# A change to a kernel

A Trainium2 kernel in raw Bass. Each change is traced through the code before it is run; then its result is given, and at the end why.

## The inputs

From the reference program:

~~~python
D_MODEL = 1024
BATCH = 1
SEQ = 256
DEPTH = 2
GDN_HEADS = 8
GDN_DK = 128
GDN_DV = 128
GDN_QK = GDN_HEADS * GDN_DK
GDN_WIDTH = GDN_HEADS * GDN_DV
GDN_CONV_CH = 2 * GDN_QK + GDN_WIDTH
CONV_WIDTH = 5
CHUNK = 64
DIFF_HEADS = 8
DIFF_DH = 64
DIFF_DV = 2 * DIFF_DH
DIFF_QK = DIFF_HEADS * 2 * DIFF_DH
DIFF_WIDTH = DIFF_HEADS * DIFF_DV
Q_BLOCK = 128
ROPE_THETA = 500000.0
ROPE_DIM = DIFF_DH // 4
EPS = 1e-6
_SEG = (GDN_QK, GDN_QK, GDN_WIDTH, 4 * GDN_HEADS, GDN_WIDTH,
        DIFF_QK, DIFF_QK, DIFF_WIDTH, DIFF_WIDTH, D_MODEL, D_MODEL)
N_IN = sum(_SEG)
SPLIT_IDX = tuple(sum(_SEG[:i + 1]) for i in range(len(_SEG) - 1))
DEPTH_2 = 1
MIX_WIDTH = D_MODEL
POOL_WIDTH = MIX_WIDTH // 2
POOL_WINDOWS = (2, 4, 8, 16)
N_POOL_GROUPS = len(POOL_WINDOWS)
POOL_GROUP_DIM = POOL_WIDTH // N_POOL_GROUPS
ATTN_WIDTH = MIX_WIDTH - POOL_WIDTH
HEAD_DIM = 64
N_ATTN_HEADS = ATTN_WIDTH // HEAD_DIM
DILATED_BRANCHES = ((128, 1), (512, 4), (2048, 16))
ATTN_BLOCK = 128
def setup_inputs(seed=0):
    out = dict(first_inputs(seed))
    for name, value in second_inputs(seed + 1).items():
        if name != "x":
            out[name + "_2"] = value
    return out
def setup_inputs(seed=0):
    import zlib
    import numpy as np
    out = dict(_drawn_inputs(seed))
    spreads = {}
    factors = {'diff_subln_w': 3.834,
     'b_router_2': 2.678,
     'b_gate_up_2': 8.0,
     'b_down_2': 8.0,
     'g_ple_2': 7.592}
    for name, (base, spread) in spreads.items():
        noise = np.random.default_rng([zlib.crc32(name.encode()), seed]).standard_normal(out[name].shape)
        drawn = base * np.exp(spread * noise) if base else spread * noise
        out[name] = __import__('jax').numpy.asarray(drawn.astype(out[name].dtype))
    for name, factor in factors.items():
        out[name] = (out[name] * factor).astype(out[name].dtype)
    return out
~~~

## The kernel

This version passes the check below. Parts that the changes do not touch are left out, as marked.

~~~python
import math
from contextlib import ExitStack
import numpy as np
import concourse.bass as bass
from concourse import mybir
F32 = mybir.dt.float32
I32 = mybir.dt.int32
ALU = mybir.AluOpType
ACT = mybir.ActivationFunctionType
AXX = mybir.AxisListType.X
P = 128
S = 256
NT = S // P
D = 1024
KC = D // P
DEPTH = 2
H = 8
PAIRS = 4
NB = 512
CH = 3 * D
CB = CH // P
TAPS = 5
PAD = TAPS // 2
AB = 3 * D
# ... lines 25 to 28 left out
BASE = 16
# ... lines 30 to 38 left out
ROPE_HALF = 8
NEG = -1e30
DIFF_SCALE = 64 ** -0.5
C_ID, C_TRI, C_STRICT, C_IOTA, C_LVL = 0, 128, 384, 512, 640
# ... lines 43 to 45 left out
C_MISC = C_ID16 + BASE
C_N = C_MISC + 12
V_NORM, V_MIX, V_FFN, V_PLE, V_FIN, V_POOL, V_N = 0, 16, 24, 32, 40, 48, 52
# ... lines 49 to 52 left out
def shape_constants():
# ... lines 54 to 94 left out
    return {"c_main": c, "c_band": band.reshape(S, 4 * S), "c_count": count.astype(np.float32), "c_bucket": oh}
def block_kernel(nc, a, out):
    ctx = ExitStack()
    with ctx:
        def sb(name, shape, dt=F32):
            return ctx.enter_context(nc.sbuf_tensor(name, shape, dt))
        sems = {}
        def s(name):
            if name not in sems:
# ... lines 104 to 112 stand in the diff
        def await_once(eng, signal):
            for name, signals in ONCE.items():
                if signal in signals:
                    eng.wait_ge(s(name), signals.index(signal) + 1)
# ... lines 117 to 121 left out
            def do(self, ins):
                self.n += 1
                ins.then_inc(self.sem, 1)
            def fence(self, but=0):
                self.eng.wait_ge(self.sem, self.base + self.n - but)
            def link(self, ins):
                self.do(ins)
                self.fence()
# ... lines 130 to 142 left out
        hT = sb("hT", [P, KC, S])
        c_main = sb("c_main_sb", [P, C_N])
        ident = c_main[:, C_ID:C_ID + P]
# ... lines 146 to 156 left out
        vec = sb("vec", [P, V_N])
        conv_wT = sb("conv_wT", [P, DEPTH * TAPS * CB])
# ... lines 159 to 163 left out
        lam_s, neg_lam = small[:, 28:32], small[:, 32:34]
        st_d, rs_d = small[:, 34:36], small[:, 36:38]
        cosb = sb("cosb", [P, NT, ROPE_HALF])
        sinb = sb("sinb", [P, NT, ROPE_HALF])
        wab = sb("wab", [P, DEPTH * KC * 4 * H])
        ab = sb("ab", [P, 4, NT, H])
        ab_t = sb("ab_t", [P, 3, 2, NT, H])
# ... lines 171 to 173 left out
        ea = sb("ea", [P, 2, H])
        R_GDN, R_SUB, R_ALOG, R_DT, R_LAM, R_N = 0, 128, 256, 272, 288, 544
        rows = sb("rows", [P, DEPTH * R_N])
        rounds_i = sb("rounds_i", [P, 1], I32)
        rel = sb("rel", [33, H])
        pos_i = sb("pos_i", [P, NT], I32)
        scratch = nc.dram_tensor("bias_scratch", (H, P, NB), F32).ap()
# ... lines 181 to 194 left out
        def wk(n, k=1):
            return view(W0 + int(n * NB), int(k * NB))
# ... lines 197 to 218 left out
            return bass.AP(one.tensor, one.offset, dims)
        Lc, Uc = (wk(10 + n).rearrange("p (d k c) -> p d k c", d=2, c=BASE) for n in range(2))
        Bc = [wk(n).rearrange("p (d k c) -> p d k c", d=2, c=BASE) for n in (12, 20)]
        tc = wk(21).rearrange("p (d k c) -> p d k c", d=2, c=BASE)
# ... lines 223 to 228 stand in the diff
        T_f, V_f = wk(2), wk(3)
        T, V = units(T_f), units(V_f)
        Lv = [units(wk(4 + q)) for q in range(TOP)]
        vbeta, kk2, us, wSt, qsoh = (units(wk(n)) for n in (7, 8, 9, 14, 15))
# ... lines 233 to 235 left out
        qkTh = wk(16)
# ... lines 237 to 268 left out
        gatesT = view(8672, 256)
# ... lines 270 to 280 left out
        pb = [ctx.enter_context(nc.psum_tensor(f"bank{n}", [P, NB], F32)) for n in range(8)]
        block = ctx.enter_context(nc.Block())
        LAYER_TILES, seen = [], [0] * SLOTS
        for pos in range(26):
# ... lines 285 to 305 left out
        def tile_read(l, pos):
# ... lines 307 to 310 left out
            if pos < 16:
                return "z_ps", l * 8 + 2 * (pos - 11)
            if pos < 24:
                return "merge_ps1", l * 8 + pos - 15
            return "xo_ps", l * 4 + pos - 21
        lay = "(k p) n -> p k n"
        @block.sync
        def _(sp):
# ... lines 319 to 336 stand in the diff
                    sp.wait_ge(s(read[slot][0]), read[slot][1])
                load(dst, src, f"w_in_slot{slot}")
                read[slot] = reader
            for l in range(DEPTH):
                for pos in range(26):
# ... lines 342 to 351 stand in the diff
                        sp.wait_ge(s("rows_stored"), 16 * (l + 1))
                        for rows_of, dst, name in ((0, E_all, "g_rows_in"), (4 * H, LT_all, "b_rows_in")):
                            load(dst.rearrange("p h u c -> p (h u c)"),
                                 rows_scratch[rows_of:rows_of + 4 * H, :].rearrange("(o r) c -> o (r c)", o=1).broadcast_to([P, 4 * H * P]), name)
                    if l == 0 and pos == 6:
                        sp.wait_ge(s("bias_rows"), H)
                        for h0, h1 in ((0, 5), (5, H)):
                            load(scratch[h0:h1].rearrange("h p n -> p h n"),
# ... lines 360 to 369 left out
            sp.wait_ge(s("x_added"), 4 * DEPTH)
# ... lines 371 to 375 left out
            for t in range(NT):
                src = bass.AP(scratch.tensor, 255 - t * P, [[NB - 1, P], [P * NB, H], [1, S]])
# ... lines 378 to 381 left out
            def expert(e, i, slots=range(6)):
                for j in slots:
                    if i is None and j in read:
                        sp.wait_ge(s(read[j][0]), read[j][1])
                    if j < 4:
                        src = gate_up_src[ds(e * D + j * 256, 256), :].rearrange("(p k) n -> p (k n)", k=2)
                    else:
                        src = down_src[ds(e * D + (j - 4) * 512, 512), :].rearrange("(p k) n -> p (k n)", k=4)
# ... lines 390 to 398 left out
            await_once(sp, "pooled")
# ... lines 400 to 424 left out
        def _(pe):
            def w_wait(l, pos):
# ... lines 427 to 429 left out
            def transpose16(src, n, ready=None, bank=0):
                for t in range(NT):
                    if ready:
                        pe.wait_ge(s(ready[0]), ready[1] + t * ready[2])
                    for kp in range(4):
                        for kk in range(2):
                            last = pe.transpose(pb[bank + kp][:, (2 * kk + t) * P:(2 * kk + t + 1) * P], src(t, 2 * kp + kk), ident)
                        if t == NT - 1:
                            last.then_inc(s("tr_ps"), 1)
                pe.wait_ge(s("tr_act"), 2 * (n + 1))
                pe.wait_ge(s("tr_dve"), 2 * (n + 1))
            def product(dst, lhs, w, n_k=KC):
                for k in range(n_k):
                    mm = pe.matmul(dst, lhs(k), w(k), start=(k == 0), stop=(k == n_k - 1))
                return mm
# ... lines 445 to 466 stand in the diff
                    if u >= 4:
                        pe.wait_ge(s("qkv_sb"), l * 12 + u - 3)
                    for b in range(2):
                        c = (2 * (u % 2) + b) * P
# ... lines 471 to 496 stand in the diff
                def norm_sums(i):
                    pe.wait_ge(s("qk_sq"), l * 8 + i + 1)
                    if i >= 2:
# ... lines 500 to 675 left out
                for g in range(2):
# ... lines 677 to 681 left out
                    for kind in range(2):
                        w = w_wait(l, 18 + 4 * g + kind)
                        src = (yaT, ybT)[kind]
# ... lines 685 to 690 left out
                for u in range(4):
                    t, g = divmod(u, 2)
                    w = w_wait(l, 24 + g)
                    product(pb[u][:, :], lambda k: mT[:, k, t * P:(t + 1) * P], lambda k: w[:, k, :]).then_inc(s("xo_ps"), 1)
# ... lines 695 to 752 left out
            def pooling():
# ... lines 754 to 759 left out
                mm.then_inc(once("pool_ps"), 1)
            def pool_mixing():
                await_once(pe, "pooled")
# ... lines 763 to 765 left out
                mm.then_inc(once("pmix_ps"), 1)
            def mix_out(u, parts):
                t, g = divmod(u, 2)
                slot = MIX_SLOTS[4 + g]
                if parts[0] == 0:
                    await_once(pe, "pmixed")
# ... lines 772 to 825 left out
            mm.then_inc(once("logits_ps"), 1)
            await_once(pe, "mask_sb")
# ... lines 828 to 831 left out
            pe.matmul(pb[1][:, 2 * NE:3 * NE], ones[:, :], msk[:, 1, :], start=False, stop=True).then_inc(once("rank_ps"), 1)
            await_once(pe, "gates_sb")
            for t in range(NT):
                mm = pe.transpose(pb[2][0:NE, t * P:(t + 1) * P], gates[:, t, :], ident)
            mm.then_inc(once("gatesT_ps"), 1)
            await_once(pe, "gatesT")
# ... lines 838 to 912 left out
            mm.then_inc(once("pT_ps"), 1)
            await_once(pe, "pT_sb")
# ... lines 915 to 917 left out
            for t in range(NT):
                for g in range(2):
                    if t == 0:
                        pe.wait_ge(s(f"w_in_slot{g}"), 16 * (LOADED[g] + 1 + n_items))
                    product(pb[2 * g + t][:, :], lambda k: hT[:, k, t * P:(t + 1) * P], lambda k: slot_w(g)[:, k, :]).then_inc(s("ple_ps"), 1)
# ... lines 923 to 925 left out
        def _(act):
# ... lines 927 to 930 left out
            def copies16(n, scale, bank=0):
                for j, kp in enumerate((0, 2)):
                    act.wait_ge(s("tr_ps"), 4 * n + kp + 1)
                    for kk in range(2):
                        k = 2 * kp + kk
                        dst, sc = scale(k)
                        last = act.activation(dst, pb[bank + kp][:, kk * S:(kk + 1) * S], ACT.Copy, scale=sc)
                    last.then_inc(s("tr_act"), 1)
# ... lines 939 to 945 left out
            def ss_rstd(steps):
                steps.link(act.activation(rstd, ss, ACT.Ln, bias=eps, scale=1.0 / D))
                act.activation(rstd, rstd, ACT.Exp, scale=-0.5).then_inc(s("rstd"), 1)
            def hT_with(at):
                return lambda k: (hT[:, k, :], vec[:, at(k)])
            for l in range(DEPTH):
# ... lines 952 to 964 stand in the diff
            for t in range(NT):
                act.wait_ge(s("x_in"), 16 * (t + 1))
                square_sum(t)
            await_once(act, "ones_set")
            for l in range(DEPTH):
                hb = l * H
# ... lines 971 to 996 stand in the diff
                        act.wait_ge(s("silu_sb"), l * 12 + u - 1)
                    act.activation(sgm[u % 2], conv_o[u % 2], ACT.Sigmoid).then_inc(s("sgm_sb"), 1)
                def unit_squares(i):
# ... lines 1000 to 1003 left out
                def unit_rnorms(i):
# ... lines 1005 to 1009 left out
                    act.activation(qk_rn[i % 2], qk_rn[i % 2], ACT.Exp, scale=-0.5).then_inc(s("qk_rn"), 1)
                def decay_exp(n):
                    for u in range(4):
                        c = n + u * H
                        last = act.activation(E_all[:, n, u, :], E_all[:, n, u, :], ACT.Relu, bias=gcum[:, c:c + 1], scale=-1.0)
                    last.then_inc(s("gd_diff"), 1)
                    act.wait_ge(s("gd_diff"), hb + n + 1)
                    act.activation(E_all[:, n], E_all[:, n], ACT.Exp, scale=-1.0).then_inc(s("gd_ex"), 1)
                for u in range(12):
                    if l == 0 and u in (7, 8):
# ... lines 1020 to 1025 stand in the diff
                unit_squares(1)
                sigmoid_unit(11)
                act.preload_act_table_set("natural_log_exp_and_others")
                act.wait_ge(s("gcum_cp"), l + 1)
                act.activation(eg[:, :], gcum[:, :], ACT.Exp)
                act.activation(gend[:, :], gend[:, :], ACT.Exp).then_inc(s("gcum_sb"), 1)
# ... lines 1032 to 1046 left out
                def level_copy(n, q):
                    act.wait_ge(s("gd_v_ps"), (hb + n) * TOP + q + 1)
                    act.activation(V, units(pb[V_BANK[q]][:, :]), ACT.Copy).then_inc(s("gd_vcopy"), 1)
                def uw_copies(n):
                    act.wait_ge(s("gd_uw_ps"), hb + n + 1)
                    act.activation(wT, units(pb[7][:, 0:2 * P]), ACT.Copy).then_inc(s("gd_uw_sb"), 1)
                    act.activation(us, units(pb[2][:, :]), ACT.Copy).then_inc(s("gd_uw_sb"), 1)
                def state_copy(n):
                    act.wait_ge(s("gd_s_ps"), hb + n + 1)
                    act.activation(St, units(pb[7][:, 2 * P:4 * P]), ACT.Copy).then_inc(s("gd_s_sb"), 1)
                def query_state(n):
                    act.wait_ge(s("gd_ws_ps"), hb + n + 1)
                    for d in range(2):
                        c = n + (1 + d) * H
                        last = act.activation(qs[:, d, :], pb[2][:, (2 + d) * P:(3 + d) * P], ACT.Copy, scale=eg[:, c:c + 1])
                    last.then_inc(s("gd_qs"), 1)
                def chunk_rstd(n):
# ... lines 1064 to 1068 left out
                    act.activation(rs_o, rs_o, ACT.Exp, scale=-0.5).then_inc(s("gd_rs"), 1)
                def attention_squares(n):
                    act.wait_ge(s("at_o_ps"), hb + n + 1)
                    for t in range(NT):
                        last = act.activation(pm[:, 0, t, 0:P], pb[5][:, t * P:(t + 1) * P], ACT.Square, accum_out=st_d[:, t:t + 1])
                    last.then_inc(s("at_ss"), 1)
                def attention_rstd(n):
                    act.wait_ge(s("at_ss"), hb + n + 1)
                    in_head.link(act.activation(rs_d, st_d, ACT.Ln, bias=eps, scale=1.0 / P))
                    act.activation(rs_d, rs_d, ACT.Exp, scale=-0.5).then_inc(s("at_rs"), 1)
                def attention_qkT(n):
                    act.wait_ge(s("at_qkT_ps"), hb + n + 1)
                    act.activation(qkTh, pb[4][:, :], ACT.Copy).then_inc(s("at_qkT"), 1)
                def attention_exps(n):
                    act.wait_ge(s("at_max"), hb + n + 1)
                    for m in range(2):
                        for t in range(NT):
                            i = 2 * m + t
                            last = act.activation(pm[:, m, t, :], pb[5 + m][:, t * S:(t + 1) * S], ACT.Exp,
                                                  bias=nmx[:, i:i + 1], scale=DIFF_SCALE, accum_out=ssum[:, i:i + 1])
                    last.then_inc(s("at_exp"), 1)
# ... lines 1090 to 1095 left out
                def z_last():
                    in_head.fence()
                    act.activation(mz, mz, ACT.Exp, scale=-1.0).then_inc(s("z_exp"), 1)
                for n in range(H):
# ... lines 1100 to 1120 left out
                    act.activation(aT, units(pb[4][:, :]), ACT.Copy).then_inc(s("at_pT"), 1)
# ... lines 1122 to 1130 left out
                def gate_exps(g, t):
# ... lines 1132 to 1138 left out
                    for m in range(2):
                        last = act.activation(mg[2 * t + m], mg[2 * t + m], ACT.Exp, scale=-1.0)
                    last.then_inc(s("merge_exp"), 1)
# ... lines 1142 to 1148 left out
                for t in range(NT):
                    act.wait_ge(s("x_added"), 4 * l + 2 * (t + 1))
                    square_sum(t)
            me.start(0)
            await_once(act, "mix_gain")
# ... lines 1154 to 1162 left out
            for t in range(NT):
                act.activation(r12[:, t:t + 1], rstd2[:, t:t + 1], ACT.Copy, scale=rstd[:, t:t + 1]).then_inc(s("r12"), 1)
            act.wait_ge(s("r12"), NT)
            def z2_copy(i):
                act.wait_ge(s("z2_ps"), i + 1)
                act.activation(z2[:, (i // 2 + 1) % 4, 0, :], pb[i % 4][:, :], ACT.Copy, scale=r12[:, 0:1]).then_inc(s("z2_sb_act"), 1)
            def pair_qk(i):
# ... lines 1170 to 1172 left out
                act.activation(qkT2, pb[4][:, :], ACT.Copy).then_inc(s("at_qkT"), 1)
            def pair_exps(i):
                act.wait_ge(s("at_max"), DEPTH * H + i + 1)
                for j in range(4):
                    p_j = p2[i % 2][:, j * S:(j + 1) * S]
                    last = act.activation(p_j, p_j, ACT.Exp, bias=nmx[:, j:j + 1])
                last.then_inc(s("at_exp"), 1)
            def pair_aT(i):
# ... lines 1181 to 1183 left out
                for m in range(2):
                    last = act.activation(aT2[:, 4 * m:4 * m + 4, :], units(pb[(7, 0)[m]][:, :]), ACT.Copy)
                last.then_inc(s("at_pT"), 1)
            def pair_oT(i):
                act.wait_ge(s("at_qkT_ps"), DEPTH * H + PAIRS + i + 1)
                act.activation(mixT[:, 4 + i, :], pb[4][:, 0:S], ACT.Copy).then_inc(s("at_qkT"), 1)
# ... lines 1190 to 1198 left out
            await_once(act, "pool_ps")
            act.activation(pooledT[:, 0:NB], pb[2][:, :], ACT.Copy)
            act.activation(pooledT[:, NB:2 * NB], pb[3][:, :], ACT.Copy).then_inc(once("pooled"), 1)
            await_once(act, "pmix_ps")
            for g in range(4):
                last = act.activation(mixT[:, g, :], pb[2 + g // 2][:, (g % 2) * S:(g % 2 + 1) * S], ACT.Copy,
                                      scale=vec[:, V_POOL + g:V_POOL + g + 1])
            last.then_inc(once("pmixed"), 1)
# ... lines 1207 to 1218 left out
            await_once(act, "top_neg")
            for t in range(NT):
                last = act.activation(gates[:, t, :], logits[:, t, :], ACT.Exp, bias=rt[:, t:t + 1])
            last.then_inc(once("gate_exp"), 1)
            await_once(act, "gatesT_ps")
            act.activation(gatesT[0:NE, :], pb[2][0:NE, 0:2 * P], ACT.Copy).then_inc(once("gatesT"), 1)
            def gathered(n):
                act.wait_ge(s("gather_ps"), n)
                act.activation(Xs, pb[3][:, :], ACT.Copy).then_inc(s("X_sb"), 1)
            def turned(n):
                act.wait_ge(s("XT_ps"), n)
                act.activation(XT, pb[3][:, :].rearrange("p (c h t) -> p c h t", c=4, h=2), ACT.Copy).then_inc(s("XT_sb"), 1)
# ... lines 1231 to 1236 left out
            with act.Fori(0, n_items) as i:
# ... lines 1238 to 1242 left out
                act.activation(ysb, pb[2][:, :], ACT.Copy).then_inc(s("y_sb"), 1)
            act.preload_act_table_set("natural_log_exp_and_others")
            await_once(act, "pT_ps")
            act.activation(pT, pb[3][:, :].rearrange("p (k t) -> p k t", k=2), ACT.Copy).then_inc(once("pT_sb"), 1)
            copies16(10, lambda k: (hT[:, k, :], vec[:, V_PLE + k:V_PLE + k + 1]))
            row_rstd(me, xn3, "x_moe")
            def last_rstd(t):
# ... lines 1250 to 1252 left out
                act.activation(rstd[:, t:t + 1], rstd[:, t:t + 1], ACT.Exp, scale=-0.5).then_inc(s("rstd"), 1)
            for u in range(4):
# ... lines 1255 to 1257 left out
                act.activation(pl[u], pl[u], ACT.Exp, scale=-1.0).then_inc(s("ple_exp"), 1)
# ... lines 1259 to 1262 left out
        def _(dve):
# ... lines 1264 to 1269 left out
            def copies16(n, scale, bank=0):
                for kp in (1, 3):
                    dve.wait_ge(s("tr_ps"), 4 * n + kp + 1)
                    for kk in range(2):
                        dst, sc = scale(2 * kp + kk)
                        src = pb[bank + kp][:, kk * S:(kk + 1) * S]
                        last = dve.tensor_copy(dst, src) if sc is None else dve.tensor_scalar(dst, src, sc, None, ALU.mult)
                    last.then_inc(s("tr_dve"), 1)
            def normed(dst, n, row, signal):
                dve.wait_ge(s("rstd"), n)
                for t in range(NT):
                    dve.scalar_tensor_tensor(dst[:, t, :], x[:, t, :], rstd[:, t:t + 1], row, ALU.mult, ALU.mult).then_inc(s(signal), 1)
            me.do(dve.memset(small[:, :], EPS))
            me.do(dve.memset(ones[:, :], 1.0))
            me.do(dve.memset(rel[32:33, :], 1.0))
            me.fence()
            me.link(dve.memset(one1, 1.0))
# ... lines 1287 to 1293 stand in the diff
                me.link(dve.tensor_tensor(ang, cosb[:, :, 0:1].broadcast_to([P, NT, ROPE_HALF]),
                                          inv_freq.unsqueeze(1).broadcast_to([P, NT, ROPE_HALF]), ALU.mult))
                MAGIC = 1.5 * 2.0 ** 23
                TWO_PI = (6.28125, 0.00193500518798828125, 2 * math.pi - 6.28125 - 0.00193500518798828125)
                for dst, quarter in ((sinb, 0.0), (cosb, 0.25)):
                    me.link(dve.tensor_scalar(turn, ang, 1.0 / (2 * math.pi), quarter, ALU.mult, ALU.add))
                    me.link(dve.tensor_scalar(turn, turn, MAGIC, None, ALU.add))
                    me.link(dve.tensor_scalar(turn, turn, MAGIC, None, ALU.subtract))
                    me.link(dve.scalar_tensor_tensor(dst[:, :, :], turn, -TWO_PI[0], ang, ALU.mult, ALU.add))
                    me.link(dve.scalar_tensor_tensor(dst[:, :, :], turn, -TWO_PI[1], dst[:, :, :], ALU.mult, ALU.add))
                    me.link(dve.scalar_tensor_tensor(dst[:, :, :], turn, -TWO_PI[2], dst[:, :, :], ALU.mult, ALU.add))
                    if quarter:
                        me.link(dve.tensor_scalar(dst[:, :, :], dst[:, :, :], math.pi / 2, None, ALU.add))
# ... lines 1307 to 1313 stand in the diff
                    me.link(dve.tensor_tensor(lam_p[:, 0:128].rearrange("p (a c) -> p a c", a=2), lp[:, :, 0, :], lp[:, :, 1, :], ALU.mult))
                    me.link(dve.tensor_reduce(lam_s[:, 2 * l:2 * l + 2], lam_p[:, 0:128].rearrange("p (a c) -> p a c", a=2), AXX, ALU.add))
                    sub = rows[:, l * R_N + R_SUB:l * R_N + R_SUB + P]
                    me.link(dve.tensor_scalar(sub, sub, one_lam[:, l:l + 1], None, ALU.mult))
                dve.tensor_scalar(lam_s, lam_s, 1.0, None, ALU.mult).then_inc(once("lam_sums"), 1)
            def lambda_ends():
                await_once(dve, "lam_exp")
                lam2 = lam_s.rearrange("p (l a) -> p l a", a=2)
# ... lines 1322 to 1325 left out
            for l in range(DEPTH):
                hb = l * H
                copies16(4 * l, lambda k: (hT[:, k, :], vec[:, l * KC + V_NORM + k:l * KC + V_NORM + k + 1]), 4)
                dve.wait_ge(s("rstd"), l + 1)
                for t in range(NT):
# ... lines 1331 to 1356 stand in the diff
                                      rr.unsqueeze(1).broadcast_to([P, 2, S]), ALU.mult).then_inc(s("qkv_sb"), 1)
                def conv_unit(u):
                    dve.wait_ge(s("qkv_sb"), l * 12 + u + 1)
                    if u >= 2:
                        dve.wait_ge(s("silu_sb"), l * 12 + u - 1)
                    for j in range(TAPS):
                        for m in range(2):
                            b = 2 * u + m
                            src, dst = conv_b[:, b, j:j + S], conv_o[u % 2][:, m * S:(m + 1) * S]
# ... lines 1366 to 1371 left out
                            ins = dve.scalar_tensor_tensor(dst, src, w, dst, ALU.mult, ALU.add)
                            if j == TAPS - 1 and m == 1:
# ... lines 1374 to 1376 left out
                def silu_unit(u):
                    dve.wait_ge(s("sgm_sb"), l * 12 + u + 1)
                    dve.tensor_tensor(qkv_unit(u), conv_o[u % 2].rearrange("p (b c) -> p b c", b=2),
# ... lines 1380 to 1388 stand in the diff
                        silu_unit(u - 1)
                    if u == 2:
                        dve.wait_ge(s("gcum_ps"), l + 1)
                        in_layer.link(dve.tensor_copy(gcum[:, :], pb[5][:, 0:32]))
                        dve.tensor_tensor(gend[:, :], pb[5][:, 32:64], gcum[:, :], ALU.subtract).then_inc(s("gcum_cp"), 1)
                        in_layer.do(dve.tensor_copy(gp[:, 0:32].rearrange("p (h u) -> p u h", u=4), gcum.rearrange("p (u h) -> p u h", u=4)))
                        dve.tensor_copy(gp[:, 32:64].rearrange("p (h u) -> p u h", u=4),
                                        ab[:, 0:2].rearrange("p d t h -> p (d t) h")).then_inc(s("gp_sb"), 1)
# ... lines 1397 to 1402 stand in the diff
                    x1, x2 = v4[:, :, :, 0:ROPE_HALF], v4[:, :, :, ROPE_HALF:2 * ROPE_HALF]
                    for t in range(NT):
                        cs = cosb[:, t:t + 1, :].broadcast_to([P, 16, ROPE_HALF])
                        sn = sinb[:, t:t + 1, :].broadcast_to([P, 16, ROPE_HALF])
# ... lines 1407 to 1423 left out
                def gram_decay(n):
# ... lines 1425 to 1430 left out
                    dve.tensor_tensor(E4, E4, kk4[:, 1:2].broadcast_to([P, 2, NT, P]), ALU.mult).then_inc(s("gd_kkd"), 1)
# ... lines 1432 to 1438 left out
                def invert_base(n0, n1):
                    a, b = 2 * n0, 2 * n1
                    in_layer.link(dve.tensor_copy(Uc[:, :, a:b, :], id16.unsqueeze(1).unsqueeze(1).broadcast_to([P, 2, b - a, BASE])))
                    def row_copies(i):
                        w = BASE - 1 - i
                        for d in range(2):
                            row, lo = (i, i + 1) if d == 0 else (BASE - 1 - i, 0)
# ... lines 1446 to 1505 left out
                def beta_kv(n):
                    kv = units(pb[4][:, :])
                    dve.wait_ge(s("gd_kv_ps"), hb + n + 1)
                    dve.tensor_tensor(vbeta.rearrange("p (d t) c -> p d t c", d=2),
                                      kv.rearrange("p (s t) c -> p s t c", s=2)[:, 1:2].broadcast_to([P, 2, NT, P]),
                                      ab[:, 0:2, :, n:n + 1].broadcast_to([P, 2, NT, P]), ALU.mult).then_inc(s("gd_vb"), 1)
# ... lines 1512 to 1627 left out
                def gate_merge(g, t):
# ... lines 1629 to 1633 left out
                    dve.tensor_tensor(qb[:, t, g * NB:(g + 1) * NB], mg[2 * t], mg[2 * t + 1], ALU.add).then_inc(s("merged"), 1)
# ... lines 1635 to 1648 left out
                    dve.tensor_tensor(xs, xs, pb[u][:, :], ALU.add).then_inc(s("x_added"), 1)
# ... lines 1650 to 1719 left out
            dve.tensor_scalar(rt[:, 0:2].unsqueeze(2), top8[:, :, 0:1], -1.0, None, ALU.mult).then_inc(once("top_neg"), 1)
# ... lines 1721 to 1726 left out
            src, dst = m_eq, pre0
            for sh in (1, 2, 4, 8, 16):
                r2.do(dve.tensor_copy(dst[:, :, 0:sh], src[:, :, 0:sh]))
                r2.link(dve.tensor_tensor(dst[:, :, sh:NE], src[:, :, sh:NE], src[:, :, 0:NE - sh], ALU.add))
                src, dst = dst, (pre1 if dst is pre0 else pre0)
# ... lines 1732 to 1734 left out
            dve.tensor_tensor(msk, msk, m_gt, ALU.add).then_inc(once("mask_sb"), 1)
# ... lines 1736 to 1852 left out
~~~

## The check

Each version is built for the chip and then run in the instruction-level simulator with its race detector on. The run must end, and the outputs must be finite and agree with the reference within bounds. A version can fail by a data race, a semaphore race, a deadlock, NaN or inf, wrong values, a read of memory that it has not written, or a refusal by the build. The simulator fills memory that was never written with NaN and refuses most reads of bytes that still belong to an earlier tile. The race detector takes semaphore waits and drains, with what follows from them, as order. Queue order serves between TensorE's matmuls and transposes, except in the row-tile case below; on another engine it does not order a compute instruction's write after an earlier compute instruction's read, whatever the distance. It also counts as data races, when nothing orders them, two engines on one PSUM bank and 32-partition quadrant, reads included; two matmuls from different row tiles of one tiling mode into one bank and quadrant; and two Pool instructions in which different Q7 cores both read or both write the same 16 partitions, the cores being counted from each operand's start partition. A wait on an engine's compute instruction covers its earlier compute instructions. Most reads of SBUF or PSUM bytes last written under another tensor's name are refused, padding included.

## Change 1, to the kernel above

~~~diff
--- before.py
+++ after.py
@@ -104,9 +104,9 @@
                 sems[name] = ctx.enter_context(nc.semaphore(name))
             return sems[name]
         ONCE = {
-            "pe_once": ("vec_ps", "pool_ps", "pmix_ps", "logits_ps", "rank_ps", "gatesT_ps", "pT_ps"),
-            "act_once": ("vec_sb", "lam_exp", "sincos", "pooled", "pmixed", "gate_exp", "gatesT", "pT_sb"),
-            "dve_once": ("ones_set", "mix_gain", "lam_sums", "angles", "top_neg", "mask_sb", "gates_sb"),
+            "pe_once": ("vec_ps", "taps_ps", "gain_ps", "pool_ps", "pmix_ps", "logits_ps", "rank_ps", "gatesT_ps", "pT_ps"),
+            "act_once": ("vec_sb", "taps_sb", "lam_exp", "sincos", "gain_sb", "pooled", "pmixed", "gate_exp", "gatesT", "pT_sb"),
+            "dve_once": ("ones_set", "lam_sums", "angles", "mix_gain", "top_neg", "mask_sb", "gates_sb"),
         }
         def once(signal):
             return next(s(name) for name, signals in ONCE.items() if signal in signals)
@@ -223,6 +223,7 @@
         gp, gpT = wk(15)[:, 0:64], wk(15)[0:64, 64:64 + P]
         rr_in, rr = wk(16, 0.5).rearrange("p (t c) -> p t c", t=NT), wk(16.5, 0.5)
         bucket = wk(13)[0:33, :]
+        gains = wk(8)[0:V_N - V_MIX, 0:P]
         bias_at = [17, 18, 19, 20, 21, 10, 11, 12]
         Us_f = [wk(n) for n in range(2)]
         Us = [units(f) for f in Us_f]
@@ -319,18 +320,16 @@
             def load(dst, src, name, **kw):
                 sp.dma_start(dst, src, **kw).then_inc(s(name), 16)
             load(c_main[:, C_ID:C_TRI], a["c_main"][:, C_ID:C_TRI], "vec_in")
+            load(wk(0)[V_NORM:V_MIX, 0:P], a["norm_w"].rearrange("l (k p) -> (l k) p", p=P), "vec_in")
             for t in range(NT):
                 load(x[:, t, :], a["x"][0, t * P:(t + 1) * P, :], "x_in")
-            load(wk(0)[V_NORM:V_MIX, 0:P], a["norm_w"].rearrange("l (k p) -> (l k) p", p=P), "vec_in")
-            for row, name in ((V_MIX, "g_mix_2"), (V_FFN, "g_ffn_2"), (V_PLE, "g_ple_2"), (V_FIN, "final_norm_w")):
-                src = a[name] if name != "final_norm_w" else a[name].rearrange("(l n) -> l n", l=1)
-                load(wk(0)[row:row + 8, 0:P], src.rearrange("l (k p) -> (l k) p", p=P), "vec_in")
-            load(wk(0)[V_POOL:V_N, 0:P], a["pool_scale_2"].rearrange("l (k p) -> (l k) p", p=P), "vec_in")
             for l in range(DEPTH):
-                load(wk(0)[0:TAPS * CB, (1 + l) * P:(2 + l) * P], a["conv_w"][l].rearrange("w (b p) -> (w b) p", p=P), "vec_in")
-            for l in range(DEPTH):
-                load(wab[:, l * 256:(l + 1) * 256].rearrange("p (k n) -> p k n", k=KC),
-                     a["w_in"][l, :, AB:AB + 4 * H].rearrange(lay, p=P), "wab_in")
+                load(wk(0)[0:TAPS * CB, (1 + l) * P:(2 + l) * P], a["conv_w"][l].rearrange("w (b p) -> (w b) p", p=P), "x_in")
+            def gain_rows():
+              for row, name in ((V_MIX, "g_mix_2"), (V_FFN, "g_ffn_2"), (V_PLE, "g_ple_2"), (V_FIN, "final_norm_w")):
+                  src = a[name] if name != "final_norm_w" else a[name].rearrange("(l n) -> l n", l=1)
+                  load(gains[row - V_MIX:row - V_MIX + 8, :], src.rearrange("l (k p) -> (l k) p", p=P), "const_in")
+              load(gains[V_POOL - V_MIX:V_N - V_MIX, :], a["pool_scale_2"].rearrange("l (k p) -> (l k) p", p=P), "const_in")
             read = {}
             def load_tile(dst, src, slot, reader):
                 if slot in read:
@@ -342,10 +341,14 @@
                     slot = LAYER_TILES[pos][0]
                     load_tile(slot_w(slot), tile_src(l, pos).rearrange(lay, p=P), slot, tile_read(l, pos))
                     if l == 0 and pos == 0:
-                        load(c_main[:, C_TRI:C_N], a["c_main"][:, C_TRI:C_N], "const_in")
-                        load(pos_i[:, :], a["positions"][0].rearrange("(t p) -> p t", p=P), "const_in", allow_slow_non_contiguous=True)
+                        for n in range(DEPTH):
+                            load(wab[:, n * 256:(n + 1) * 256].rearrange("p (k n) -> p k n", k=KC),
+                                 a["w_in"][n, :, AB:AB + 4 * H].rearrange(lay, p=P), "wab_in")
+                    if l == 0 and pos == 1:
+                        load(c_main[:, C_TRI:C_MISC], a["c_main"][:, C_TRI:C_MISC], "const_in")
                         load(rel[0:32, :], a["rel_bias_2"], "const_in")
                         load(bucket, a["c_bucket"], "const_in")
+                        gain_rows()
                     if pos == 5:
                         sp.wait_ge(s("gpT_sb"), l + 1)
                         load(rows_scratch, gpT, "rows_stored")
@@ -445,22 +448,25 @@
             def blk(ap):
                 return lambda t, k: ap[:, t, k * P:(k + 1) * P]
             await_once(pe, "ones_set")
-            pe.wait_ge(s("vec_in"), 16 * (7 + DEPTH))
-            pe.transpose(pb[0][:, 0:V_N], wk(0)[0:V_N, 0:P], ident[0:V_N, 0:V_N])
+            pe.wait_ge(s("vec_in"), 16 * 2)
+            pe.transpose(pb[0][:, 0:V_MIX], wk(0)[0:V_MIX, 0:P], ident[0:V_MIX, 0:V_MIX]).then_inc(once("vec_ps"), 1)
+            pe.wait_ge(s("x_in"), 16 * (NT + DEPTH))
             for l in range(DEPTH):
                 last = pe.transpose(pb[1][:, l * P:l * P + TAPS * CB], wk(0)[0:TAPS * CB, (1 + l) * P:(2 + l) * P],
                                     ident[0:TAPS * CB, 0:TAPS * CB])
-            last.then_inc(once("vec_ps"), 1)
+            last.then_inc(once("taps_ps"), 1)
             for l in range(DEPTH):
                 hb = l * H
-                transpose16(blk(x), 4 * l, ("x_added", 4 * l - 2, 2) if l > 0 else ("x_in", 16, 16), 4)
+                transpose16(blk(x), 4 * l, ("x_added", 4 * l - 2, 2) if l > 0 else None, 4)
+                def ab_product():
+                    for t in range(NT):
+                        mm = product(pb[6][:, t * 32:(t + 1) * 32], lambda k: hT[:, k, t * P:(t + 1) * P],
+                                     lambda k: wab[:, l * 256 + k * 32:l * 256 + (k + 1) * 32])
+                    mm.then_inc(s("ab_ps"), 1)
                 if l == 0:
-                    await_once(pe, "vec_sb")
-                    pe.wait_ge(s("wab_in"), 16 * DEPTH)
-                for t in range(NT):
-                    mm = product(pb[6][:, t * 32:(t + 1) * 32], lambda k: hT[:, k, t * P:(t + 1) * P],
-                                 lambda k: wab[:, l * 256 + k * 32:l * 256 + (k + 1) * 32])
-                mm.then_inc(s("ab_ps"), 1)
+                    await_once(pe, "taps_sb")
+                else:
+                    ab_product()
                 for u in range(12):
                     if u % 2 == 0:
                         w = w_wait(l, u // 2)
@@ -471,26 +477,32 @@
                         mm = product(pb[u % 4][:, b * S:(b + 1) * S], lambda k: w[:, k, c:c + P], lambda k: hT[:, k, :])
                     mm.then_inc(s("qkv_ps"), 1)
                     if u == 0:
+                        if l == 0:
+                            pe.wait_ge(s("wab_in"), 16 * DEPTH)
+                            ab_product()
                         pe.wait_ge(s("rr_in"), NT * (l + 1))
                         for t in range(NT):
                             mm = pe.matmul(pb[4][:, t * P:(t + 1) * P], rr_in[:, t, :], ident, start=True, stop=True)
                         mm.then_inc(s("rr_ps"), 1)
                     elif l == 0 and u in (6, 7):
-                        pe.wait_ge(s("const_in"), 16 * 4)
+                        pe.wait_ge(s("const_in"), 16 * 8)
                         for h in range(4 * (u - 6), 4 * (u - 5)):
                             if h >= 2:
                                 pe.wait_ge(s("bias_rows"), h - 1)
                             pe.matmul(pb[(4, 7)[h % 2]][:, :], rel[:, h:h + 1].broadcast_to([33, P]), bucket,
                                       start=True, stop=True).then_inc(s("bias_ps"), 1)
-                    if u == 1:
+                    if u == 2:
                         pe.wait_ge(s("g_sb"), l + 1)
                         if l == 0:
-                            pe.wait_ge(s("const_in"), 16 * 4)
+                            pe.wait_ge(s("const_in"), 16 * 8)
                         for d in range(2):
                             g_d = ab[:, 2 + d, :, :].rearrange("p t h -> p (t h)")
                             pe.matmul(pb[5][:, d * 16:(d + 1) * 16], tri[:, d, :], g_d, start=True, stop=True)
                             mm = pe.matmul(pb[5][:, 32 + d * 16:32 + (d + 1) * 16], ones[:, :], g_d, start=True, stop=True)
                         mm.then_inc(s("gcum_ps"), 1)
+                    elif l == 0 and u == 3:
+                        pe.wait_ge(s("const_in"), 16 * 8)
+                        pe.transpose(pb[6][:, 0:V_N - V_MIX], gains, ident[0:V_N - V_MIX, 0:V_N - V_MIX]).then_inc(once("gain_ps"), 1)
                     elif u == 4:
                         pe.wait_ge(s("gp_sb"), l + 1)
                         pe.transpose(pb[5][0:64, P:2 * P], gp, ident).then_inc(s("gpT_ps"), 1)
@@ -952,13 +964,16 @@
                 for off, n, src in ((R_ALOG, 16, a["a_log"][l:l + 1].rearrange("o d h -> o (d h)")),
                                     (R_DT, 16, a["dt_bias"][l:l + 1].rearrange("o d h -> o (d h)")),
                                     (R_LAM, 256, a["diff_lambda"][l:l + 1].rearrange("o d h -> o (d h)")),
-                                    (R_GDN, P, a["gdn_norm_w"][l:l + 1, :]), (R_SUB, P, a["diff_subln_w"][l:l + 1, :])):
+                                    (R_SUB, P, a["diff_subln_w"][l:l + 1, :]), (R_GDN, P, a["gdn_norm_w"][l:l + 1, :])):
                     act.dma_start(rows[:, l * R_N + off:l * R_N + off + n], src.broadcast_to([P, n])).then_inc(s("rows_in"), 16)
+            act.dma_start(c_main[:, C_MISC:C_N], a["c_main"][:, C_MISC:C_N]).then_inc(s("rows_in"), 16)
+            act.dma_start(pos_i[:, :], a["positions"][0].rearrange("(t p) -> p t", p=P), allow_slow_non_contiguous=True).then_inc(s("rows_in"), 16)
             act.preload_act_table_set("natural_log_exp_and_others")
             await_once(act, "vec_ps")
-            act.activation(vec[:, :], pb[0][:, 0:V_N], ACT.Copy)
+            act.activation(vec[:, 0:V_MIX], pb[0][:, 0:V_MIX], ACT.Copy).then_inc(once("vec_sb"), 1)
+            await_once(act, "taps_ps")
             act.activation(conv_wT[:, 0:TAPS * CB], pb[1][:, 0:TAPS * CB], ACT.Copy)
-            act.activation(conv_wT[:, TAPS * CB:2 * TAPS * CB], pb[1][:, P:P + TAPS * CB], ACT.Copy).then_inc(once("vec_sb"), 1)
+            act.activation(conv_wT[:, TAPS * CB:2 * TAPS * CB], pb[1][:, P:P + TAPS * CB], ACT.Copy).then_inc(once("taps_sb"), 1)
             await_once(act, "vec_sb")
             def square_sum(t):
                 in_layer.do(act.activation(kb[:, t, :], x[:, t, :], ACT.Square, accum_out=ss[:, t:t + 1]))
@@ -971,26 +986,25 @@
                 copies16(4 * l, lambda k: (hT[:, k, :], vec[:, l * KC + V_NORM + k:l * KC + V_NORM + k + 1]), 4)
                 in_layer.fence()
                 ss_rstd(in_layer)
+                if l == 0:
+                    await_once(act, "lam_sums")
+                    act.activation(lam_s, lam_s, ACT.Exp).then_inc(once("lam_exp"), 1)
+                    await_once(act, "angles")
+                    act.activation(cosb[:, :, :], cosb[:, :, :], ACT.Sin)
+                    act.activation(sinb[:, :, :], sinb[:, :, :], ACT.Sin).then_inc(once("sincos"), 1)
+                    act.preload_act_table_set("natural_log_exp_and_others")
                 act.wait_ge(s("ab_ps"), l + 1)
                 act.wait_ge(s("rstd"), l + 1)
                 for t in range(NT):
                     last = act.activation(ab[:, :, t, :], pb[6][:, t * 32:(t + 1) * 32].rearrange("p (c h) -> p c h", c=4),
                                           ACT.Copy, scale=rstd[:, t:t + 1])
                 last.then_inc(s("ab_sb"), 1)
-                if l == 0:
-                    act.wait_ge(s("rows_in"), 16 * 5 * DEPTH)
                 act.wait_ge(s("ab_neg"), l + 1)
                 in_layer.link(act.activation(ab_t[:, 1], ab_t[:, 1], ACT.Exp))
                 in_layer.do(act.activation(ab_t[:, 1], ab_t[:, 1], ACT.Ln, bias=one1))
                 in_layer.do(act.activation(ab[:, 0:2], ab[:, 0:2], ACT.Exp, scale=-1.0))
                 act.activation(ea[:, :, :], rows[:, l * R_N + R_ALOG:l * R_N + R_ALOG + 16].rearrange("p (d h) -> p d h", d=2),
                                ACT.Exp).then_inc(s("ab_exp"), 1)
-                if l == 0:
-                    await_once(act, "lam_sums")
-                    act.activation(lam_s, lam_s, ACT.Exp).then_inc(once("lam_exp"), 1)
-                    await_once(act, "angles")
-                    act.activation(cosb[:, :, :], cosb[:, :, :], ACT.Sin)
-                    act.activation(sinb[:, :, :], sinb[:, :, :], ACT.Sin).then_inc(once("sincos"), 1)
                 def sigmoid_unit(u):
                     act.wait_ge(s("conv_sb"), l * 12 + u + 1)
                     if u >= 2:
@@ -1020,6 +1034,9 @@
                         for h in range(4 * (u - 7), 4 * (u - 6)):
                             act.wait_ge(s("bias_ps"), h + 1)
                             act.activation(wk(bias_at[h]), pb[(4, 7)[h % 2]][:, :], ACT.Copy).then_inc(s("bias_rows"), 1)
+                    if l == 0 and u == 4:
+                        await_once(act, "gain_ps")
+                        act.activation(vec[:, V_MIX:V_N], pb[6][:, 0:V_N - V_MIX], ACT.Copy).then_inc(once("gain_sb"), 1)
                     if u > 0:
                         sigmoid_unit(u - 1)
                 unit_squares(0)
@@ -1287,7 +1304,6 @@
             dve.tensor_scalar(ones[:, 0:1], ones[:, 0:1], 1.0, None, ALU.mult).then_inc(once("ones_set"), 1)
             await_once(dve, "ones_set")
             await_once(dve, "vec_sb")
-            dve.tensor_tensor(vec[:, V_MIX:V_MIX + KC], vec[:, V_MIX:V_MIX + KC], vec[:, V_FIN:V_FIN + KC], ALU.mult).then_inc(once("mix_gain"), 1)
             def angle_rows():
                 me.link(dve.tensor_copy(cosb[:, :, 0:1], pos_i[:, :].unsqueeze(2)))
                 ang, turn = wk(5)[:, 0:16].rearrange("p (t c) -> p t c", t=NT), wk(5)[:, 16:32].rearrange("p (t c) -> p t c", t=NT)
@@ -1307,7 +1323,7 @@
                     me.link(dve.tensor_scalar(dst[:, :, :], dst[:, :, :], 3.141592, -3.141592, ALU.min, ALU.max))
                 dve.tensor_scalar(sinb[:, :, :], sinb[:, :, :], 1.0, None, ALU.mult).then_inc(once("angles"), 1)
             def lambda_sums():
-                dve.wait_ge(s("const_in"), 16 * 4)
+                dve.wait_ge(s("rows_in"), 16 * (5 * DEPTH + 2))
                 lam_p = wk(6)
                 for l in range(DEPTH):
                     lp = rows[:, l * R_N + R_LAM:l * R_N + R_LAM + 256].rearrange("p (a b c) -> p a b c", a=2, b=2)
@@ -1331,26 +1347,25 @@
                     dve.tensor_scalar(rr_in[:, t, :], ones[:, :], rstd[:, t:t + 1], None, ALU.mult).then_inc(s("rr_in"), 1)
                 in_layer.do(dve.memset(conv_b[:, 0:H, 0:PAD], 0.0))
                 in_layer.do(dve.memset(conv_b[:, 0:H, PAD + S:XC], 0.0))
-                dve.wait_ge(s("ab_sb"), l + 1)
-                if l == 0:
-                    dve.wait_ge(s("rows_in"), 16 * 5 * DEPTH)
-                z = ab[:, 2:4]
-                dt_row = rows[:, l * R_N + R_DT:l * R_N + R_DT + 16].rearrange("p (d h) -> p d h", d=2).unsqueeze(2).broadcast_to([P, 2, NT, H])
-                in_layer.link(dve.tensor_tensor(z, z, dt_row, ALU.add))
-                in_layer.do(dve.tensor_scalar(ab_t[:, 0], z, 0.0, None, ALU.max))
-                in_layer.link(dve.tensor_scalar(ab_t[:, 2], z, -1.0, None, ALU.mult))
-                dve.tensor_tensor(ab_t[:, 1], z, ab_t[:, 2], ALU.min).then_inc(s("ab_neg"), 1)
-                dve.wait_ge(s("ab_exp"), l + 1)
-                in_layer.do(dve.tensor_scalar(ab[:, 0:2], ab[:, 0:2], 1.0, None, ALU.add))
-                in_layer.link(dve.tensor_tensor(ab_t[:, 0], ab_t[:, 0], ab_t[:, 1], ALU.add))
-                in_layer.do(dve.reciprocal(ab[:, 0:2], ab[:, 0:2]))
-                in_layer.link(dve.tensor_scalar(ab_t[:, 0], ab_t[:, 0], -1.0, None, ALU.mult))
-                dve.tensor_tensor(z, ab_t[:, 0], ea[:, :, :].unsqueeze(2).broadcast_to([P, 2, NT, H]), ALU.mult).then_inc(s("g_sb"), 1)
                 if l == 0:
                     lambda_sums()
                     angle_rows()
                     lambda_ends()
                     await_once(dve, "sincos")
+                def decay_rates():
+                    dve.wait_ge(s("ab_sb"), l + 1)
+                    z = ab[:, 2:4]
+                    dt_row = rows[:, l * R_N + R_DT:l * R_N + R_DT + 16].rearrange("p (d h) -> p d h", d=2).unsqueeze(2).broadcast_to([P, 2, NT, H])
+                    in_layer.link(dve.tensor_tensor(z, z, dt_row, ALU.add))
+                    in_layer.do(dve.tensor_scalar(ab_t[:, 0], z, 0.0, None, ALU.max))
+                    in_layer.link(dve.tensor_scalar(ab_t[:, 2], z, -1.0, None, ALU.mult))
+                    dve.tensor_tensor(ab_t[:, 1], z, ab_t[:, 2], ALU.min).then_inc(s("ab_neg"), 1)
+                    dve.wait_ge(s("ab_exp"), l + 1)
+                    in_layer.do(dve.tensor_scalar(ab[:, 0:2], ab[:, 0:2], 1.0, None, ALU.add))
+                    in_layer.link(dve.tensor_tensor(ab_t[:, 0], ab_t[:, 0], ab_t[:, 1], ALU.add))
+                    in_layer.do(dve.reciprocal(ab[:, 0:2], ab[:, 0:2]))
+                    in_layer.link(dve.tensor_scalar(ab_t[:, 0], ab_t[:, 0], -1.0, None, ALU.mult))
+                    dve.tensor_tensor(z, ab_t[:, 0], ea[:, :, :].unsqueeze(2).broadcast_to([P, 2, NT, H]), ALU.mult).then_inc(s("g_sb"), 1)
                 def scale_unit(u):
                     dve.wait_ge(s("qkv_ps"), l * 12 + u + 1)
                     dve.tensor_tensor(qkv_unit(u), pb[u % 4][:, :].rearrange("p (b c) -> p b c", b=2),
@@ -1380,9 +1395,15 @@
                                       sgm[u % 2].rearrange("p (b c) -> p b c", b=2), ALU.mult).then_inc(s("silu_sb"), 1)
                 dve.wait_ge(s("rr_ps"), l + 1)
                 in_layer.link(dve.tensor_copy(rr, pb[4][:, 0:S]))
+                if l == 0:
+                    await_once(dve, "taps_sb")
+                if l > 0:
+                    decay_rates()
                 scale_unit(0)
                 for u in range(12):
                     conv_unit(u)
+                    if l == 0 and u == 0:
+                        decay_rates()
                     if u < 11:
                         scale_unit(u + 1)
                     if u > 0:
@@ -1397,6 +1418,9 @@
                     elif u == 5:
                         dve.wait_ge(s("gpT_ps"), l + 1)
                         dve.tensor_copy(gpT, pb[5][0:64, P:2 * P]).then_inc(s("gpT_sb"), 1)
+                    elif l == 0 and u == 6:
+                        await_once(dve, "gain_sb")
+                        dve.tensor_tensor(vec[:, V_MIX:V_MIX + KC], vec[:, V_MIX:V_MIX + KC], vec[:, V_FIN:V_FIN + KC], ALU.mult).then_inc(once("mix_gain"), 1)
                 silu_unit(11)
                 def rotate(t4):
                     v4 = t4.rearrange("p t (g c) -> p t g c", g=16)
~~~

### Trace

1. The diff, hunk by hunk.
- `ONCE`: adds `taps_ps`, `gain_ps`, `taps_sb`, `gain_sb`; moves `mix_gain` behind `angles`.
- `gains = wk(8)[0:36, 0:128]`.
- SP: norm rows go second on `vec_in`; conv taps move to `x_in`; gain rows become five `const_in` loads; `wab` follows tile 0; the constants follow tile 1; `C_MISC` and `pos_i` leave SP.
- PE: separate transposes to pb[0] (16 columns) and pb[1]; `ab_product` into pb[6] after u=0 in layer 0; gcum moves to u=2; gain transpose into pb[6] at u=3.
- ACT: row DMAs reordered, two more on `rows_in`; split copies; lambda Exp and Sin moved ahead of the `ab_ps` wait; gain copy at u=4.
- DVE: `lambda_sums` waits on `rows_in`; `decay_rates` moved; `taps_sb` awaited; `mix_gain` at u=6.

2. Signal order against tuple order. PE emits `vec_ps`, `taps_ps`, then `gain_ps` in layer 0 u=3: values 1, 2, 3. ACT emits `vec_sb` 1, `taps_sb` 2, `lam_exp` 3, `sincos` 4, `gain_sb` 5 at u=4, with `pooled` much later. DVE emits `ones_set` 1, `lam_sums` 2, `angles` 3, `mix_gain` 4 at u=6. Each tuple matches its engine's program order, and `await_once` derives the value from the index.

3. DMA counts. `vec_in`: the identity and the norm rows, 32, and PE waits `16 * 2`. `x_in`: two x tiles and two tap loads, 64, and PE waits `16 * (NT + DEPTH)`. `const_in`: c_main, rel, bucket, four gains, pool_scale = 8, and the PE waits are `16 * 8`. `rows_in`: 5*2+2 = 12, and DVE waits `16 * (5 * DEPTH + 2)`. `wab_in`: 2, waited as 32. These waits are for full totals.

4. Does `x_in` have a wait that other increments can meet? ACT waits 16, then 32, while taps may bring it to 64. The Trainium skill's DMA page warns that two DMAs in flight on one semaphore can meet a threshold together. The version before already had ACT wait for 16 on `x_in`, and the given check accepted it. The wait for 32 is now the same kind of intermediate wait on the same issuer, with later loads behind it. On silicon this is weak; for the detector no new kind of wait appears. It stays as a small residual risk.

5. wk(0) and the first banks. The norm transpose reads rows 0:16, columns 0:128; the taps read rows 0:120, columns 128:384. Both loads are awaited. DVE's `vec_sb` wait no longer covers the tap transposes, so can DVE overwrite wk(0) early? Its `copies16` first waits `tr_ps`, which PE increments after the tap transposes. Closed. ACT reads pb[0] while PE writes pb[1]: different banks. PE's first product into pb[0] follows `await_once(pe, "taps_sb")`, value 2, covering both ACT reads.

6. Layer 0 transposes use pb[4..7] with `ready=None`. x is complete through the earlier `x_in` wait of 64. The `tr_act`/`tr_dve` waits end the reads of pb[4..7], so `ab_product` into pb[6] and the rr products into pb[4] after u=0 are ordered.

7. Deadlock in the start-up. ACT after `ss_rstd` awaits `lam_sums`. DVE has passed copies16, `rstd` and rr_in, then runs `lambda_sums` (only `rows_in`, issued by ACT beforehand) and emits 2. `angle_rows` emits `angles` before `lambda_ends` awaits `lam_exp`. ACT emits `lam_exp`, awaits `angles`, emits `sincos`. No cycle. Then DVE waits `rr_ps`: PE u=0 needs tile 0, wab and rr_in, all without DVE's later work.
DVE then takes taps, scale_unit(0), conv_unit(0), `decay_rates`. ACT has `ab_ps`, writes `ab_sb`, waits `ab_neg`, gives `ab_exp`; DVE gives `g_sb`. ACT has not entered its sigmoid loop, and conv_unit(0) needs no sigmoid. Closed.

8. Middle trips, layer 0. PE u=2 writes pb[2], waits `g_sb` 1 and `const_in` 128. SP issues those loads right after tile 1, before the `gpT_sb` wait at pos 5. DVE at u=2 does conv_unit(2), then scale_unit(3), which needs `qkv_ps` 4, thus PE past gcum; `g_sb` was given at DVE u=0, so PE passes. Then `gcum_ps` is there. PE u=3 transposes the gains without a further DVE signal. u=4 waits `qkv_sb` 1 and `gp_sb`, which DVE gives at u=2. ACT u=4 awaits `gain_ps` 3, already issued at PE u=3. DVE u=6 awaits `gain_sb`, given before ACT's sigmoid_unit(3). The bias exchange at u=6,7 is unaltered. Last trips touch nothing new.

9. Layer 1. PE: transposes, `ab_product` at once, u=0 product, rr. DVE waits `rr_ps`, then `decay_rates`, then scale_unit(0). PE runs u=0,1,2 without needing `qkv_sb` and stops for `g_sb` 2, which DVE produces from `ab_sb`. No cycle. SP's wait at pos 5 follows u=5 as before.

10. pb[6] in u=3. The last read is ACT's `ab` copy, before `ab_sb`, hence before `g_sb`, which PE awaited at u=2. The gain copy by ACT at u=4 precedes `unit_squares(0)`; `norm_sums` waits for `qk_sq` from that, whatever bank its omitted lines name. Is there a same-bank clash with other readers? None is printed.

11. Coverage lost by removing `const_in` from DVE and `rows_in` from ACT. DVE's reader of id16 comes after u=2, where `gcum_ps` implies PE's `const_in` 128. Between `lambda_sums` and that point DVE's printed lines use `one_lam`, `inv_freq` and `pos_i`. The offsets of the first two are in left-out lines; the diff's split suggests C_MISC, but this is not printed. `pos_i` is covered by `rows_in`. ACT reads `rows` for `ea` after `lam_sums`, which DVE gives behind `rows_in` 192; `dt_row` is covered by DVE's own wait.

12. Step counters. `in_layer.do` for the pad memsets is fenced by `in_layer.link(dve.tensor_copy(rr, ...))` before conv. `decay_rates` uses its own links in program order; `fence(but)` counts back from the newest step, so extra earlier steps only tighten nothing wrongly. The final z write signals `g_sb`; DVE's `ab` read for gp comes after `gcum_ps`, which PE gives after `g_sb`.

13. wk(8). Is it otherwise written before PE u=3? Printed users: lam 6, angle 5, bucket 13, gp 15, rr 16, bias 10-12 and 17-21 at u≥7, `kk2` on 8 only in the heads. The placement of conv_o, sgm and the squares is left out; no printed line conflicts.

14. Operands and vec. The gain rows fill 0:32 and 32:36 of `gains`, so all 36x128 are written; the identity slice is 36x36, the output [128,36], within one bank. ACT copies 36 columns to vec 16:52. The DVE multiply waits for them. ACT awaits `mix_gain` before later use. Early copies read only vec 0:16. `preload_act_table_set` after Sin restores the Exp/Ln set. The two-space indent in `gain_rows` is consistent.

15. Weighing. No printed line fails. The remaining risks are hidden placement around wk(8), the hidden C_MISC names, and the shared `x_in`. The riskiest new access is the gain transpose into pb[6], closed by `pe.wait_ge(s("g_sb"), l + 1)` at u=2. The forecast is that the check passes.

Verdict before the run: it passes the check (chance of passing: 83 in 100).

### Result

The version passed the check.

## Why change 1 passed

A near version failed with a semaphore race:

~~~text
SemaphoreRace: SP (I-65) increments semaphore 100:vec_in from 32 to 48 and is not ordered after PE (I-316)'s wait for it >= 32, which can be met by SP (I-52) (incremented it to 16), SP (I-53) (incremented it to 32) and also by SP (I-53) (incremented it to 32) and this update: on hardware the wait may pass after either.
~~~

From that version to this one:

~~~diff
--- before.py
+++ after.py
@@ -329,6 +329,6 @@
               for row, name in ((V_MIX, "g_mix_2"), (V_FFN, "g_ffn_2"), (V_PLE, "g_ple_2"), (V_FIN, "final_norm_w")):
                   src = a[name] if name != "final_norm_w" else a[name].rearrange("(l n) -> l n", l=1)
-                  load(gains[row - V_MIX:row - V_MIX + 8, :], src.rearrange("l (k p) -> (l k) p", p=P), "vec_in")
-              load(gains[V_POOL - V_MIX:V_N - V_MIX, :], a["pool_scale_2"].rearrange("l (k p) -> (l k) p", p=P), "vec_in")
+                  load(gains[row - V_MIX:row - V_MIX + 8, :], src.rearrange("l (k p) -> (l k) p", p=P), "const_in")
+              load(gains[V_POOL - V_MIX:V_N - V_MIX, :], a["pool_scale_2"].rearrange("l (k p) -> (l k) p", p=P), "const_in")
             read = {}
             def load_tile(dst, src, slot, reader):
@@ -486,5 +486,5 @@
                         mm.then_inc(s("rr_ps"), 1)
                     elif l == 0 and u in (6, 7):
-                        pe.wait_ge(s("const_in"), 16 * 3)
+                        pe.wait_ge(s("const_in"), 16 * 8)
                         for h in range(4 * (u - 6), 4 * (u - 5)):
                             if h >= 2:
@@ -495,5 +495,5 @@
                         pe.wait_ge(s("g_sb"), l + 1)
                         if l == 0:
-                            pe.wait_ge(s("const_in"), 16 * 3)
+                            pe.wait_ge(s("const_in"), 16 * 8)
                         for d in range(2):
                             g_d = ab[:, 2 + d, :, :].rearrange("p t h -> p (t h)")
@@ -502,5 +502,5 @@
                         mm.then_inc(s("gcum_ps"), 1)
                     elif l == 0 and u == 3:
-                        pe.wait_ge(s("vec_in"), 16 * 7)
+                        pe.wait_ge(s("const_in"), 16 * 8)
                         pe.transpose(pb[6][:, 0:V_N - V_MIX], gains, ident[0:V_N - V_MIX, 0:V_N - V_MIX]).then_inc(once("gain_ps"), 1)
                     elif u == 4:
~~~

The easiest place to break was the shared load semaphores. The near version put the five gain-row loads on `vec_in` as well. PE waits there for `16 * 2`, the identity and the norm rows, while later gain loads can raise it further. The message names this: the increment from 32 to 48 is not ordered after PE's wait for 32. Its rule is that, without an earlier wait for the full total, a load's increment that the wait did not count must be ordered after that wait or after the increments that the wait counted. The Trainium skill's DMA page gives the chip's reason: a DMA's partial engine increments can fill another's count (not run).

Here the five loads signal `const_in`. Together with `c_main`, `rel` and `bucket` they make eight, and every PE wait there is `16 * 8`, the full total. `vec_in` ends at 32, the value waited for.

`x_in` is similar: ACT waits for 16 and 32 while the total is 64. What protects it is order: `await_once(act, "taps_ps")` comes first, and PE signals that after `pe.wait_ge(s("x_in"), 16 * (NT + DEPTH))`. All four loads have therefore landed before ACT's smaller waits.

The trace in hindsight. The forecast was right. Step 3 decided it: the PE waits on `vec_in` and `const_in` are for full totals, 32 and 128, and on `vec_in` that is exactly where the near version differs.
Step 4 is false. It calls ACT's `x_in` waits "the same kind of intermediate wait on the same issuer, with later loads behind it". ACT has already awaited `taps_ps`, which follows PE's wait for 64, so nothing is still in flight. The "small residual risk" there is closed by the code.
Step 5 says `taps_sb` covers "both ACT reads"; there are three, one of pb[0] and two of pb[1], all covered.
Steps 10, 11 and 13 rested partly on left-out lines; the pass settles their doubts for the simulator only.

To carry over. When loads are regrouped on DMA semaphores, compare each wait with the semaphore's final total. For every smaller wait, find the line that orders the later increments after it or after the increments it counts, or an earlier wait for the full total.
